# A change to a kernel

A Trainium2 kernel in Tile. Each change is traced through the code before it is run; then its result is given, and at the end why.

## The inputs

From the reference program:

~~~python
D_MODEL = 1024
BATCH = 1
SEQ = 1024
DEPTH = 1
HEAD_DIM = 64
Q_BLOCK = 128
RMS_EPS = 1e-6
NEG_INF = -1e30
FORCE_SCORE = 1e9
N_BUCKETS = 32
BUCKET_EXACT = 16
BUCKET_MAX_DIST = 2048
A_HEADS = 4
A_CMP_LEN = 32
A_CMP_STRIDE = 16
A_PHI_HIDDEN = 128
A_SEL_BLOCK = 64
A_SEL_TOPK = 16
A_WINDOW = 512
B_GROUPS = ((128, 1), (512, 4), (2048, 16))
B_HEADS_PER_GROUP = 2
B_HEADS = B_HEADS_PER_GROUP * len(B_GROUPS)
C_HEADS = 4
D_HEADS = 4
D_Q_LORA = 256
D_KV_LORA = 128
D_NOPE = 64
D_ROPE = 32
D_VDIM = 64
ROPE_THETA = 10000.0
D_FF = 2816
FFN_CONV_WIDTH = 3
N_BRANCHES = 4
IN_SPLITS = (
    A_HEADS * HEAD_DIM,
    6 * HEAD_DIM,
    3 * A_HEADS,
    3 * B_HEADS * HEAD_DIM,
    3 * C_HEADS * HEAD_DIM,
    C_HEADS,
    D_Q_LORA,
    D_KV_LORA,
    D_ROPE,
)
D_IN = sum(IN_SPLITS)
A_OUT = A_HEADS * HEAD_DIM
B_OUT = B_HEADS_PER_GROUP * HEAD_DIM
C_OUT = C_HEADS * HEAD_DIM
D_OUT = D_HEADS * D_VDIM
kernel_name = 'hybrid_nsa_dilated_fox_mla_block'
~~~

The reference program's inputs, by name, type and shape:

~~~text
x: float32 [1, 1024, 1024]
rel_bias_table: float32 [32, 10]
norm_attn_pre: float32 [1, 1024]
norm_attn_post: float32 [1, 1024]
norm_ffn_pre: float32 [1, 1024]
norm_ffn_post: float32 [1, 1024]
w_in: float32 [1, 1024, 2992]
nsa_cmp_pos: float32 [1, 32, 64]
nsa_phi_k_w1: float32 [1, 2048, 128]
nsa_phi_k_w2: float32 [1, 128, 64]
nsa_phi_v_w1: float32 [1, 2048, 128]
nsa_phi_v_w2: float32 [1, 128, 64]
fox_forget_bias: float32 [1, 4]
mla_q_norm: float32 [1, 256]
mla_kv_norm: float32 [1, 128]
mla_w_uq: float32 [1, 256, 384]
mla_w_ukv: float32 [1, 128, 512]
w_branch_a: float32 [1, 256, 1024]
w_branch_b: float32 [1, 128, 1024]
w_branch_c: float32 [1, 256, 1024]
w_branch_d: float32 [1, 256, 1024]
w_merge_gate: float32 [1, 4, 1024, 1024]
w_o: float32 [1, 1024, 1024]
ffn_w_up: float32 [1, 1024, 5632]
ffn_conv_w: float32 [1, 3, 5632]
ffn_conv_b: float32 [1, 5632]
ffn_w_down: float32 [1, 2816, 1024]
~~~

## The kernel

This version passes the check below. Parts that the changes do not touch are left out, as marked.

~~~python
import math
from contextlib import ExitStack
import numpy as np
import concourse.bass as bass
from concourse import mybir
F32 = mybir.dt.float32
F32R = mybir.dt.float32r
BF16 = mybir.dt.bfloat16
AF = mybir.ActivationFunctionType
ALU = mybir.AluOpType
PSUM = bass.MemoryType.PSUM
DRAM = bass.MemoryType.DRAM
D = 1024
S = 1024
KT = 8
FF = 2816
NJ = FF // 128
EPS = 1e-6
NEG = -1e30
CLAMP = 1e20
BIG = 3.0e38
ROWS = 10
NFILL = 7
TM = 432
FILL = [(br, m) for br in (1, 2) for m in reversed(range(8))][:NFILL]
LOW = 10 ** 6
BUFS = dict(qs=4, ks=4, kl=4, vs=2, vt=1, P=4, th=2, tl=2, bias=2, ot=2, fo=2, nm=8)
RLEN = 1920
def _buckets(dist):
    dist = np.maximum(dist, 0)
    d = np.maximum(dist, 1).astype(np.float64)
    large = 16 + np.floor(np.log(d / 16) / math.log(2048 / 16) * 16).astype(np.int64)
    return np.where(dist < 16, dist, np.minimum(large, 31))
# ... lines 34 to 65 left out
def body(tc, a, out):
    nc = tc.nc
    ctx = ExitStack()
    pool = lambda name, bufs=1, **kw: tc.tile_pool(name=name, bufs=bufs, **kw)
    A, V, G, T, SP = nc.scalar, nc.vector, nc.gpsimd, nc.tensor, nc.sync
    drp = ctx.enter_context(pool("drp", space=DRAM))
    rows_d = drp.tile([ROWS, RLEN], F32, name="rows_d")
    skew_d = [drp.tile([129 * 1281], F32, name=f"skew_d{i}") for i in range(6)]
    skew1_d = [drp.tile([65 * 516], F32, name=f"skew1_d{i}") for i in range(2)]
    skew2_d = [drp.tile([65 * 129], F32, name=f"skew2_d{i}") for i in range(2)]
    o_d = drp.tile([896, S], F32, name="o_d")
    act_d = [drp.tile([128, S], F32, name=f"act_d{j}") for j in range(NJ)]
    x1_d = drp.tile([S, D], F32, name="x1_d")
    st_d = drp.tile([S, 4], F32, name="st_d")
    gate_d = [drp.tile([128, S], F32, name=f"gate_d{i}") for i in range(len(FILL))]
    cp = ctx.enter_context(pool("const"))
    wp = ctx.enter_context(pool("wp"))
    hp = ctx.enter_context(pool("hp"))
    def big_tile(name, dt=F32R):
        return hp.tile([128, KT, 512], dt, name=name, tag="h", bufs=4)
    epst = cp.tile([128, 1], F32, name="epst")
    V.memset(epst, EPS)
    sqt = cp.tile([128, 1], F32, name="sqt")
    A.activation(sqt, epst, AF.Sqrt)
    miscc = cp.tile([128, 384], F32, name="miscc")
    ident, tri, ones = miscc[:, 0:128], miscc[:, 128:256], miscc[:, 256:384]
    def split_weights(hi, lo, raw, eng, scale):
        if scale == 1.0:
            A.copy(hi, raw)
            eng.tensor_tensor(lo, raw, hi.bitcast(F32), op=ALU.subtract)
        else:
            A.mul(hi, raw, scale)
            eng.tensor_scalar(raw, raw, scale, None, op0=ALU.mult)
            eng.tensor_tensor(lo, raw, hi.bitcast(F32), op=ALU.subtract)
    def load_weights(src, shape, pool_=None, scale=1.0, eng=None):
        pool_ = pool_ or wp
        raw = wp.tile([128] + shape, F32, name="wraw", tag="wraw", bufs=2)
        SP.dma_start(raw, src)
        hi = pool_.tile([128] + shape, F32R, name="whi", tag="whi", bufs=2)
        lo = pool_.tile([128] + shape, F32R, name="wlo", tag="wlo", bufs=2)
        split_weights(hi, lo, raw, eng or V, scale)
        return hi, lo
    def gemm(ps, lhs, rhs, kts, first=True, last=True):
        n = len(kts)
        for ii, kt in enumerate(kts):
            lh, ll = lhs(kt)
            rh, rl = rhs(kt)
            T.matmul(ps, lh, rh, start=first and ii == 0, stop=False)
            T.matmul(ps, lh, rl, start=False, stop=False)
            T.matmul(ps, ll, rh, start=False, stop=last and ii == n - 1)
    def row_rstd(rs, sums):
        A.activation(rs, sums, AF.Sqrt, bias=epst[:, 0:1], scale=1.0 / D)
        V.reciprocal(rs, rs)
    def gain_rows(i, pool_, **kw):
        g = pool_.tile([128, D], F32, name=f"grow{i}", **kw)
        SP.dma_start(g, bass.AP(tensor=a["gains"].tensor, offset=a["gains"].offset + i * D, ap=[[0, 128], [1, D]]))
        return g
    def to_features(src, psum, dst, b):
        hi, lo = dst
        c = slice(128 * b, 128 * b + 128)
        kh = 0
        while kh < KT:
            tp = psum("tp")
            n = tp.shape[1]
            for k in range(n):
                T.transpose(tp[:, k], src[:, 128 * (kh + k):128 * (kh + k) + 128], ident)
            A.copy(hi[:, kh:kh + n, c], tp)
            V.tensor_tensor(lo[:, kh:kh + n, c], tp, hi[:, kh:kh + n, c].bitcast(F32), op=ALU.subtract)
            kh += n
    H = [(big_tile(f"hh{hf}"), big_tile(f"hl{hf}")) for hf in range(2)]
    def h_half(hf):
        return lambda kt: (H[hf][0][:, kt], H[hf][1][:, kt])
    with ExitStack() as c1:
# ... lines 139 to 144 left out
        def bank(shape=(128, 512), dt=F32):
            return psd.tile(list(shape), dt, name="pd", tag="pd")
        def tile4(name, tag, shape=(128, S), dt=F32R):
            return ap.tile(list(shape), dt, name=name, tag=tag, bufs=BUFS[tag])
        def fill_tile(i):
            br, m = FILL[i]
            w = []
            for ch in range(2):
                raw = ap.tile([128, 4, 128], F32, name="fraw", tag="fraw", bufs=1)
                SP.dma_start(raw, a["wg"][br, m, :, 4 * ch:4 * ch + 4])
                fh = ap.tile([128, 4, 128], F32R, name="fh", tag="fh", bufs=2)
                fl = ap.tile([128, 4, 128], F32R, name="fl", tag="fl", bufs=2)
                split_weights(fh, fl, raw, G, 1.0)
                w += [(fh[:, k], fl[:, k]) for k in range(4)]
            for hf in range(2):
                ps = psf.tile([128, 512], F32, name="pf", tag="pf")
                with tc.high_priority(offset=-LOW):
                    gemm(ps, lambda k: w[k], h_half(hf), range(KT))
                t = ap.tile([128, 512], F32, name="ft", tag="ft", bufs=1)
                A.activation(t, ps, AF.Tanh, scale=0.5)
                A.dma_start(gate_d[i][:, 512 * hf:512 * hf + 512], t)
        fills = iter(range(len(FILL)))
        def fill():
            i = next(fills, None)
            if i is not None:
                fill_tile(i)
        def weights_tm(src):
            w = {}
            big = [ap.tile([128, 4, TM], F32R, name="w4", tag="vs", bufs=BUFS["vs"]) for _ in range(2)]
            for i in range(4):
                raw = wp.tile([128, 2, TM], F32, name="wraw", tag="wraw", bufs=2)
# ... lines 176 to 187 left out
        def load_x():
            b = len(xs)
            x = tile4(f"x{b}", "ks", (128, S), F32)
            SP.dma_start(x, a["x"][128 * b:128 * b + 128, :])
            xs.append(x)
# ... lines 193 to 198 left out
        latg = ap.tile([128, 3], F32, name="latg")
        SP.dma_start(latg, a["latg"])
        rot = ap.tile([128, 2, 8, 16], F32, name="rot")
        SP.dma_start(rot, a["rot"])
        kvn = (tile4("kvnhi", "kl"), tile4("kvnlo", "kl"))
        sm = ap.tile([128, 8, 48], F32, name="sm")
        tm = [tile4("tm", "bias" if i < 2 else "ot", (128, 2, TM), F32) for i in range(4)]
        for b in range(8):
            hn = tile4("hn", "P", (128, S), F32)
            rs = ap.tile([128, 2], F32, name="rs0", tag="rs0", bufs=2)
# ... lines 209 to 211 left out
            to_features(hn, lambda n: pst.tile([128, 4, 128], F32, name=n, tag="pt"), H[b // 4], b % 4)
# ... lines 213 to 216 left out
        cmf = ap.tile([128, 8, 64], F32, name="cmf", tag="th", bufs=BUFS["th"])
        SP.dma_start(cmf, a["cmpmask"])
        cmpmask = ap.tile([128, 8, 64], BF16, name="cmpmask")
        V.tensor_copy(cmpmask, cmf)
        dmf = ap.tile([128, 2, 384], F32, name="dmf", tag="bias", bufs=BUFS["bias"])
        SP.dma_start(dmf, a["diagmask"])
        masks = ap.tile([128, 2, 384], BF16, name="masks")
        V.tensor_copy(masks, dmf)
        dmask, wmask = masks[:, 0], masks[:, 1]
        idb = ap.tile([128, 128], BF16, name="idb")
        V.tensor_copy(idb, ident)
        def bias_tile():
            return ap.tile([128, 1152], F32, name="toep", tag="bias", bufs=BUFS["bias"])
        def toeplitz(row):
            t, src = bias_tile(), skew_d[row]
            SP.dma_start(t, bass.AP(tensor=src.tensor, offset=src.offset + 127, ap=[[1280, 128], [1, 1152]]))
            return t
        def project(src, scale=1.0):
            hi, lo = load_weights(src, [KT, 128], scale=scale, eng=G)
            for hf in range(2):
                ps = bank()
                gemm(ps, lambda kt: (hi[:, kt, :], lo[:, kt, :]), h_half(hf), range(KT))
                yield hf, ps
        def cs(hf):
            return slice(512 * hf, 512 * hf + 512)
        def permuted(ap_, hf, kind):
            if kind == "n":
                return ap_[:, cs(hf)]
            if kind == "u":
                return ap_.rearrange("p (r s i) -> p r s i", r=4, s=4)[:, :, :, 32 * hf:32 * hf + 32]
            return ap_.rearrange("p (r i s) -> p r s i", r=4, s=4)[:, :, :, 32 * hf:32 * hf + 32]
        def psin(ap_, kind):
            return ap_ if kind == "n" else ap_.rearrange("p (i s r) -> p r s i", r=4, s=4)
        def split(hi, lo, ps, kind):
            A.copy(hi, psin(ps, kind))
            lo_of(lo, hi, ps, kind)
        def lo_of(lo, hi, ps, kind):
            V.tensor_tensor(lo, psin(ps, kind), hi.bitcast(F32), op=ALU.subtract)
        def q_pair(src, kind="n"):
            qs = [ap.tile([128, S], F32R, name="qs", tag="qs", bufs=BUFS["qs"]) for _ in range(2)]
            for hf, ps in project(src, 0.125):
                split(permuted(qs[0][0:64], hf, kind), permuted(qs[0][64:128], hf, kind), ps[0:64], kind)
                split(permuted(qs[1][64:128], hf, kind), permuted(qs[1][0:64], hf, kind), ps[64:128], kind)
            return qs
        def k_pair(src, kind="n", shared=False):
            ks = [ap.tile([128, S], F32R, name="ks", tag="ks", bufs=BUFS["ks"]) for _ in range(2)]
            kl = [ap.tile([128, S], F32R, name="kl", tag="kl", bufs=BUFS["kl"]) for _ in range(2)]
            for hf, ps in project(src):
                for e in range(2):
                    pe = ps[64 * e:64 * e + 64]
                    for d in range(2):
                        A.copy(permuted(ks[e][64 * d:64 * d + 64], hf, kind), psin(pe, kind))
                    if shared:
                        for d in range(2):
                            lo_of(permuted(kl[e][64 * d:64 * d + 64], hf, kind),
                                  permuted(ks[e][64 * d:64 * d + 64], hf, kind), pe, kind)
                    else:
                        lo_of(permuted(kl[e][64 * e:64 * e + 64], hf, kind),
                              permuted(ks[e][64 * e:64 * e + 64], hf, kind), pe, kind)
            if not shared:
                for e in range(2):
                    o = 64 - 64 * e
                    G.tensor_copy(kl[e][o:o + 64], kl[e][64 * e:64 * e + 64].bitcast(F32))
            return ks, kl
        def v_pair(src, kind="n"):
            vt = ap.tile([128, S], F32, name="vt", tag="vt", bufs=BUFS["vt"])
            for hf, ps in project(src):
                A.copy(permuted(vt, hf, kind), psin(ps, kind))
            vs = ap.tile([128, 2, 8, 128], F32R, name="vs", tag="vs", bufs=BUFS["vs"])
            for hb in range(2):
                tp = pst.tile([128, 4, 2, 64], F32, name="vtp", tag="pt")
                for b in range(4):
                    c = (4 * hb + b) * 128
                    T.transpose(tp[:, b], vt[:, c:c + 128], ident)
                tv = tp.rearrange("p b h d -> p h b d")
                hi, lo = vs[:, :, 4 * hb:4 * hb + 4, 0:64], vs[:, :, 4 * hb:4 * hb + 4, 64:128]
                A.copy(hi, tv)
                V.tensor_tensor(lo, tv, hi.bitcast(F32), op=ALU.subtract)
            return vs
        def softmax_rows(chunks, clamp=BIG, stat=None, two=False, into=None):
            P = ap.tile([128, S], F32, name="P", tag="P", bufs=BUFS["P"]) if into is None else into
            nm = ap.tile([128, 8], F32, name="nm", tag="nm", bufs=BUFS["nm"])
            prev, c0 = clamp, 0
            for i, (passes, n, bias) in enumerate(chunks):
                ps = pss.tile([128, 512], F32, name="ps", tag="ps")
                for j, (l, r, at) in enumerate(passes):
                    w = r.shape[-1]
                    if two:
                        T.matmul(ps[:, at:at + w], l, r, start=j % 2 == 0, stop=j % 2 == 1)
                    else:
                        T.matmul(ps[:, at:at + w], l, r, start=j == 0, stop=j == len(passes) - 1)
                m = nm[:, i:i + 1] if stat is None or i < len(chunks) - 1 else stat[0]
                V.tensor_tensor_reduce(P[:, c0:c0 + n], ps[:, 0:n], bias, -1.0, prev, ALU.add, ALU.min,
                                       accum_out=m)
                prev = m
                c0 += n
            den = nm[:, 6:7] if stat is None else stat[1]
            A.activation(P[:, 0:c0], P[:, 0:c0], AF.Exp, bias=prev, scale=-1.0, accum_out=den)
            return P, c0, den, nm
        def normalize(P, n, den, nm, gate=None, guard=False):
            rc = nm[:, 7:8]
            if guard:
                V.tensor_scalar_max(den, den, 1e-30)
            V.reciprocal(rc, den)
            if gate is None:
                V.tensor_scalar(P[:, 0:n], P[:, 0:n], rc, None, op0=ALU.mult)
            else:
                V.tensor_scalar(P[:, 0:n], P[:, 0:n], rc, gate, op0=ALU.mult, op1=ALU.mult)
        def pv(pvt, P2, blocks, first, last):
            groups = [blocks[0:1]] if len(blocks) % 2 else []
            groups += [blocks[i:i + 2] for i in range(len(blocks) % 2, len(blocks), 2)]
            done = 0
            for bl in groups:
                kr = bl[0][1]
                slots = [(b, q) for b in range(len(bl)) for q in range(2)]
                holes = [x for x in slots if bl[x[0]][0][x[1]] is None]
                if len(bl) == 2 and holes in ([(1, 0)], [(0, 1)]):
                    slots = [(1, 0), (1, 1), (0, 0), (0, 1)]
                at = {x: i for i, x in enumerate(slots)}
                i0 = 1 if holes and at[holes[0]] == 0 else 0
                i1 = len(slots) - (1 if holes and i0 == 0 else 0)
                tp = pst.tile([128, 4, 128], F32, name="ptp", tag="pt")
                for x in slots[i0:i1]:
                    c = bl[x[0]][0][x[1]]
                    T.transpose(tp[0:kr, at[x]], P2[x[1]][:, c:c + kr], ident)
                th = ap.tile([128, 4, 128], F32R, name="th", tag="th", bufs=BUFS["th"])
                tl = ap.tile([128, 4, 128], F32R, name="tl", tag="tl", bufs=BUFS["tl"])
                for x in holes:
                    G.memset(th[:, at[x]].bitcast(F32), 0.0)
                    G.memset(tl[:, at[x]].bitcast(F32), 0.0)
                A.copy(th[0:kr, i0:i1], tp[0:kr, i0:i1])
                V.tensor_tensor(tl[0:kr, i0:i1], tp[0:kr, i0:i1], th[0:kr, i0:i1].bitcast(F32), op=ALU.subtract)
                for b, (_, _, vs) in enumerate(bl):
                    done += 1
                    fi, la = first and done == 1, last and done == len(blocks)
                    sl = slice(at[b, 0], at[b, 0] + 2)
                    ph = th[0:kr, sl].rearrange("p b k -> p (b k)")
                    pl = tl[0:kr, sl].rearrange("p b k -> p (b k)")
                    if not la:
                        T.matmul(pvt, vs, ph, start=fi, stop=False)
                    T.matmul(pvt[0:64], vs[:, 0:64], pl, start=False, stop=False)
                    if la:
                        T.matmul(pvt, vs, ph, start=False, stop=True)
        def fold(dst, pvt, e):
            tmp = ap.tile([128, 256], F32, name="fo", tag="fo", bufs=BUFS["fo"])
            o_, s_ = slice(64 * e, 64 * e + 64), slice(64 - 64 * e, 128 - 64 * e)
            V.tensor_copy(tmp[o_], pvt[s_])
            V.tensor_tensor(dst, pvt[o_], tmp[o_], op=ALU.add)
        def new_pv():
            return psv.tile([128, 256], F32, name="pvt", tag="pv")
        def q_passes(qs, ks, kl, qb, k0, n):
            q = slice(128 * qb, 128 * qb + 128)
            return [(qs[:, q], ks[:, k0:k0 + n], 0), (qs[:, q], kl[:, k0:k0 + n], 0)]
        def cuts(k0, k1):
            n = k1 - k0
            if n <= 512:
                return [(k0, n)]
            n1 = 256 if n - 256 <= 512 else 512
            return [(k0, n - n1), (k1 - n1, n1)]
        def causal_chunks(mk, qb, k0, k1, bias):
            o = 896 - 128 * qb
            return [(mk(qb, c, max(n, 256)), n, bias[:, o + c:o + c + n]) for c, n in cuts(k0, k1)]
        def causal_blocks(vs, k1, at=0):
            return [((at + 128 * b, at + 128 * b), 128, vs[:, b]) for b in range(k1 - 1)] + [
                ((None, at + 128 * (k1 - 1)), 128, vs[:, k1 - 1])]
        def new_ot():
            return ap.tile([128, S], F32, name="ot", tag="ot", bufs=BUFS["ot"])
        def rotate(x, n):
# ... lines 385 to 388 left out
            t = ap.tile([128, 4, 256], F32, name="rt", tag="P", bufs=BUFS["P"])
# ... lines 390 to 396 left out
        KC = ap.tile([128, 64], F32R, name="KC")
        KCL = ap.tile([128, 64], F32R, name="KCL")
        VC = ap.tile([128, 128], F32R, name="VC")
        kvc = ap.tile([128, S], F32, name="kvc", tag="vt", bufs=BUFS["vt"])
        for hf, ps in project(a["win"][0]):
            A.copy(kvc[:, cs(hf)], ps)
        blk = [tile4("blk", "vs", (128, 16, 2, 64), F32) for _ in range(2)]
        posT = ap.tile([128, 32], F32, name="posT")
# ... lines 405 to 409 left out
        w2 = ap.tile([128, 192], F32, name="w2")
# ... lines 411 to 422 left out
        lss = ap.tile([128, 2, 8], F32, name="lss")
        kinds = ((0, 128, [kvn], 2), (176, 256, qn, 0))
        for i, (c0, n, dst, gc) in enumerate(kinds):
            for b in range(8):
                sq = ap.tile([128, 256], F32, name="lsq", tag="fo", bufs=BUFS["fo"])
# ... lines 428 to 434 left out
        for i, (c0, n, dst, gc) in enumerate(kinds):
            for k in range(n // 128):
                for hb in range(2):
                    tp = pst.tile([128, 4, 128], F32, name="ltp", tag="pt")
# ... lines 439 to 446 left out
        raw = wp.tile([128, 512], F32, name="wraw", tag="wraw", bufs=2)
# ... lines 448 to 450 left out
        raw = wp.tile([128, 2, 384], F32, name="wraw", tag="wraw", bufs=2)
        SP.dma_start(raw, a["wuq"])
        split_weights(wq[0], wq[1], raw, G, 1.0)
        gate = ap.tile([128, 8, 12], F32, name="gate")
        A.activation(gate, sm[:, :, 32:44], AF.Tanh, scale=0.5)
        V.tensor_scalar(gate, gate, 1.0, 0.5, op0=ALU.add, op1=ALU.mult)
        fb = ap.tile([128, 4], F32, name="fb")
        SP.dma_start(fb, a["fbias"])
        z = ap.tile([128, 8, 4], F32, name="z")
        V.tensor_tensor(z, sm[:, :, 44:48], fb[:, None, :].to_broadcast([128, 8, 4]), op=ALU.add)
        zn = ap.tile([128, 8, 4], F32, name="zn")
        A.activation(zn, z, AF.Abs)
        A.activation(zn, zn, AF.Exp, scale=-1.0)
        A.activation(zn, zn, AF.Ln, bias=1.0)
        V.tensor_scalar(z, z, 0.0, None, op0=ALU.min)
        V.tensor_tensor(z, z, zn, op=ALU.subtract)
        cum = ap.tile([128, 8, 4], F32, name="cum")
        zf = z.rearrange("p b h -> p (b h)")
        pt1 = pst.tile([128, 64], F32, name="cumps", tag="pt")
        T.matmul(pt1[:, 0:32], tri, zf, start=True, stop=True)
        T.matmul(pt1[:, 32:64], ones, zf, start=True, stop=True)
        tot = ap.tile([128, 8, 4], F32, name="tot")
# ... lines 473 to 476 left out
        hx = ap.tile([128, 2, 64], F32, name="hx")
        ps = bank((128, 128))
# ... lines 479 to 481 left out
        V.tensor_copy(hx.rearrange("p d c -> p (d c)"), ps)
        hx = hx.rearrange("p d c -> p (d c)")
        u = ap.tile([128, 128], F32, name="u")
        V.tensor_tensor(u, hx, hx, op=ALU.mult)
        V.tensor_scalar(u, u, 0.044715, 1.0, op0=ALU.mult, op1=ALU.add)
        V.tensor_tensor(u, u, hx, op=ALU.mult)
        A.activation(u, u, AF.Tanh, scale=math.sqrt(2.0 / math.pi))
        V.scalar_tensor_tensor(u, u, 1.0, hx, op0=ALU.add, op1=ALU.mult)
        V.tensor_scalar(u, u, 0.5, None, op0=ALU.mult)
# ... lines 491 to 493 left out
        ps = bank()
# ... lines 495 to 497 left out
        ps = bank()
# ... lines 499 to 501 left out
        tab = ap.tile([32, ROWS], F32, name="tab")
        SP.dma_start(tab, a["tab"])
        for c in range(0, RLEN, 480):
            oh = ap.tile([32, 480], F32, name="oh", tag="th", bufs=BUFS["th"])
            SP.dma_start(oh, a["onehot"][:, c:c + 480])
            rsb = ap.tile([ROWS, 480], F32, name="rsb", tag="tl", bufs=BUFS["tl"])
# ... lines 508 to 511 left out
            A.dma_start(rows_d[:, c:c + 480], rsb)
        def skew(dst, row, c0, n, parts, pitch):
            A.dma_start(bass.AP(tensor=dst.tensor, offset=dst.offset, ap=[[pitch, parts], [1, n]]),
                         bass.AP(tensor=rows_d.tensor, offset=rows_d.offset + row * RLEN + c0, ap=[[0, parts], [1, n]]))
        fill()
        kn = [tile4("kn0", "P", dt=F32), tile4("kn1", "ot", dt=F32)]
        for pr in range(2):
# ... lines 519 to 546 left out
        for hb in range(2):
            tp = pst.tile([96, 512], F32, name="krp", tag="pt")
# ... lines 549 to 556 left out
        causal = bias_tile()
        SP.dma_start(causal, a["causal"])
        for pr in range(2):
            QD, KD = [], []
            for e in range(2):
# ... lines 562 to 573 left out
                for hb in range(2):
                    tp = pst.tile([96, 512], F32, name="qtp", tag="pt")
# ... lines 576 to 579 left out
                KD.append(kd)
                QD.append(qd)
            fill()
            ot = new_ot()
            for e in range(2):
                (qh, ql), (kh, kl_) = QD[e], KD[e]
                def mk(qb, k0, n):
                    q, k = slice(128 * qb, 128 * qb + 128), slice(k0, k0 + n)
                    return [(qh[0:96, q], kh[0:96, k], 0), (ql[0:96, q], kh[0:96, k], 0), (qh[0:96, q], kl_[0:96, k], 0)]
                for g in range(4):
                    pvt = new_pv()
                    P2 = []
                    for qb in (2 * g, 2 * g + 1):
                        P, n, den, nm = softmax_rows(causal_chunks(mk, qb, 0, 128 * qb + 128, causal))
                        normalize(P, n, den, nm)
                        P2.append(P)
                    pv(pvt, P2, causal_blocks(vd[pr][:, e], 2 * g + 2), True, True)
                    fold(ot[64 * e:64 * e + 64, 256 * g:256 * g + 256], pvt, e)
            A.dma_start(o_d[640 + 128 * pr:640 + 128 * pr + 128, :], ot)
        ks, kl = k_pair(a["win"][1], shared=True)
        va = v_pair(a["win"][2])
        for pr in range(2):
            qs = q_pair(a["win"][3 + pr])
            ot = new_ot()
            for e in range(2):
                h = 2 * pr + e
                fill()
                bias = toeplitz(h)
                for g in range(4):
# ... lines 609 to 618 left out
                    for qb in (2 * g, 2 * g + 1):
                        P = ap.tile([128, S], F32, name="P", tag="P", bufs=BUFS["P"])
# ... lines 621 to 631 left out
                    else:
                        k0 = 2 * g - 4
                        bl = [((64 + 128 * i if i < 5 else None, 64 + 128 * (i - 1) if i else None), 128, va[:, 1, k0 + i])
                              for i in range(6)]
                    pv(pvt, P2, [((0, 0), 128, VC)] + bl, False, True)
                    fold(ot[64 * e:64 * e + 64, 256 * g:256 * g + 256], pvt, e)
            A.dma_start(o_d[128 * pr:128 * pr + 128, :], ot)
        for pr in range(2):
            ks, kl = k_pair(a["win"][6 + 3 * pr])
            qs = q_pair(a["win"][5 + 3 * pr])
            vc = v_pair(a["win"][7 + 3 * pr])
            ot = new_ot()
            for e in range(2):
                h = 2 * pr + e
                fill()
                nck = ap.tile([128, S], F32, name="nck", tag="bias", bufs=BUFS["bias"])
                for hb in range(2):
                    tp = pst.tile([128, 4, 128], F32, name="ctp", tag="pt")
# ... lines 650 to 652 left out
                for g in range(4):
                    pvt = new_pv()
                    P2 = []
                    for qb in (2 * g, 2 * g + 1):
                        ch = []
                        for kk, n in cuts(0, 128 * qb + 128):
                            ps_ = q_passes(qs[e], ks[e], kl[e], qb, kk, max(n, 256))
                            if kk + n == 128 * qb + 128:
                                m0 = 0 if qb else 128
                                ps_.insert(1, (idb, dmask[:, m0:m0 + 256], max(n, 256) - 256))
                            ch.append((ps_, n, nck[:, kk:kk + n]))
                        P, n, den, nm = softmax_rows(ch)
                        normalize(P, n, den, nm)
                        P2.append(P)
                    pv(pvt, P2, causal_blocks(vc[:, e], 2 * g + 2), True, True)
                    fold(ot[64 * e:64 * e + 64, 256 * g:256 * g + 256], pvt, e)
            A.dma_start(o_d[384 + 128 * pr:384 + 128 * pr + 128, :], ot)
        st0 = ap.tile([128, 8, 2, 2], F32, name="st0")
        st1 = ap.tile([128, 8, 2, 2], F32, name="st1")
        ks, kl = k_pair(a["win"][12])
        qs = q_pair(a["win"][11])
        vb = v_pair(a["win"][13])
        ot0 = new_ot()
# ... lines 676 to 698 left out
        for e in range(2):
            bt = ap.tile([128, 2, 512], F32, name="bt", tag="bias", bufs=BUFS["bias"])
# ... lines 701 to 727 left out
        st1n = ap.tile([128, 8, 2, 2], F32, name="st1n")
# ... lines 729 to 731 left out
        mw = ap.tile([128, 4, 8, 2], F32, name="mw")
# ... lines 733 to 746 left out
        for hb in range(2):
            for i in (1, 2):
                tp = pst.tile([128, 4, 128], F32, name="wtp", tag="pt")
# ... lines 750 to 754 left out
                else:
                    V.tensor_tensor(permuted(ot1, hb, "u"), permuted(ot1, hb, "u"), psin(tv, "u"), op=ALU.mult)
                    o0 = psin(ot0[:, cs(hb)], "u")
                    V.tensor_tensor(o0, o0, permuted(ot1, hb, "u"), op=ALU.add)
        A.dma_start(o_d[256:384, :], ot0)
    hq = ctx.enter_context(pool("hq"))
    merged = [hq.tile([128, KT, 512], F32, name=f"mg{hf}", tag="g", bufs=2) for hf in range(2)]
    psq = ctx.enter_context(pool("psq", space=PSUM))
    def pq(name, tag="q"):
        return psq.tile([128, D], F32, name=name, tag=tag, bufs=2)
    wo = []
    def load_wo():
        k = len(wo)
        if k < 2:
            hi, lo = [hq.tile([128, D], F32R, name="wo" + h, tag="w0", bufs=4) for h in "hl"]
        else:
            if k == 2:
                wo_t[:] = [big_tile(f"wo{i}").rearrange("p (i k) t -> p i (k t)", k=2) for i in range(3)]
            hi, lo = [wo_t[h][:, k - 2] if k < 6 else wo_t[2][:, 2 * (k - 6) + h] for h in range(2)]
        raw = wp.tile([128, D], F32, name="wraw", tag={4: "whi", 5: "wlo"}.get(k, "wraw"), bufs=2)
        SP.dma_start(raw, a["wo"][128 * k:128 * k + 128, :])
        split_weights(hi, lo, raw, V, 1.0)
        wo.append((hi, lo))
    wo_t = []
    def merged_block(b, pool_):
        hf, c = b // 4, slice(128 * (b % 4), 128 * (b % 4) + 128)
        tags = ("whi", "wlo") if pool_ is wp else ("mh", "ml")
        mh, ml = [pool_.tile([128, KT, 128], F32R, name=n, tag=t, bufs=2) for n, t in zip(("mh", "ml"), tags)]
        for k in ((slice(0, 6), slice(6, 8)) if b == 0 else (slice(0, 8),)):
            A.mul(mh[:, k], merged[hf][:, k, c], 0.5)
            V.scalar_tensor_tensor(ml[:, k], merged[hf][:, k, c], 0.5, mh[:, k].bitcast(F32),
                                   op0=ALU.mult, op1=ALU.subtract)
        return mh, ml
    with pool("p2") as p2:
        branches = ((3, 640, 2), (0, 0, 2), (2, 384, 2), (1, 256, 1))
        O = {}
        for br, f0, nk in branches:
            for k in range(nk):
                raw = p2.tile([128, S], F32, name="oraw", tag="oraw", bufs=2)
                A.dma_start(raw, o_d[f0 + 128 * k:f0 + 128 * k + 128, :])
                oh = p2.tile([128, S], F32R, name=f"oh{br}{k}")
                ol = p2.tile([128, S], F32R, name=f"ol{br}{k}")
                split_weights(oh, ol, raw, V, 1.0)
                O[br, k] = oh, ol
        for m in range(KT):
            braw = p2.tile([128, 7, 128], F32, name="braw", tag="braw", bufs=1)
            SP.dma_start(braw, a["wbr"][m])
            bh = p2.tile([128, 7, 128], F32R, name="bh", tag="bh", bufs=1)
            bl = p2.tile([128, 7, 128], F32R, name="bl", tag="bl", bufs=1)
            split_weights(bh, bl, braw, V, 1.0)
            pgb = {}
            te = []
            for i in [i for i, f in enumerate(FILL) if f[1] == m]:
                for hf in range(2):
                    te.append(p2.tile([128, 512], F32, name="te", tag="te", bufs=2))
                    SP.dma_start(te[hf], gate_d[i][:, 512 * hf:512 * hf + 512])
            def gate(br):
                early = (br, m) in FILL
                if not early:
                    gh, gl = load_weights(a["wg"][br, m], [KT, 128])
                for hf in range(2):
                    pgb[br, hf] = pq("pgb", "qr"[hf])
                    if not early:
                        gemm(pgb[br, hf][:, 0:512], lambda k: (gh[:, k], gl[:, k]), h_half(hf), range(KT))
            def branch(br, f0, nk):
                early = (br, m) in FILL
                kt0 = f0 // 128
                for hf in range(2):
                    c = slice(512 * hf, 512 * hf + 512)
                    t = te[hf] if early else p2.tile([128, 512], F32, name="tg", tag="tg", bufs=2)
                    pg, pb = pgb[br, hf][:, 0:512], pgb[br, hf][:, 512:1024]
                    gemm(pb, lambda k: (bh[:, kt0 + k], bl[:, kt0 + k]),
                         lambda k: (O[br, k][0][:, c], O[br, k][1][:, c]), range(nk))
# ... lines 828 to 845 left out
    def operand(t):
        return t[:, 0:4], t[:, 4:8]
    B = {"11": None, "21": operand(hs.tile([128, KT, 512], F32R, name="b21"))}
    with pool("p3") as p3:
        def put(jobs):
            tp = pq("tp", "r").rearrange("p (k t) -> p k t", k=KT)
            for i, (src, _, _) in enumerate(jobs):
                for k in range(4):
                    T.transpose(tp[:, 4 * i + k], src[:, 128 * k:128 * k + 128], ident)
            for i, (_, name, b) in enumerate(jobs):
                hi, lo = [t[:, :, 128 * b:128 * b + 128] for t in B[name]]
                A.copy(hi, tp[:, 4 * i:4 * i + 4])
                V.tensor_tensor(lo, tp[:, 4 * i:4 * i + 4], hi.bitcast(F32), op=ALU.subtract)
        ys = []
        lo_f, hi_f = slice(0, 512), slice(512, 1024)
        def sums_1(b, e1, e2):
            y, z = ys[b], ys[b - 4]
            e1.tensor_tensor(z[:, lo_f], y[:, lo_f], z[:, lo_f], op=ALU.subtract)
            e2.tensor_tensor(y[:, lo_f], y[:, hi_f], y[:, lo_f], op=ALU.subtract)
        def sums_2(b, e):
            y, z = ys[b], ys[b - 4]
            e.tensor_tensor(y[:, hi_f], y[:, hi_f], z[:, lo_f], op=ALU.subtract)
            e.tensor_tensor(z[:, hi_f], z[:, hi_f], y[:, hi_f], op=ALU.subtract)
        for b in range(8):
# ... lines 870 to 877 left out
            x = p3.tile([128, D], F32, name="xt", tag="xt", bufs=2)
# ... lines 879 to 892 left out
            if b == 4:
                B["22"] = operand(hq.tile([128, KT, 512], F32R, name="b22", tag="g", bufs=2))
# ... lines 895 to 898 left out
            y = p3.tile([128, D], F32, name=f"y{b}")
            sq = p3.tile([128, D], F32, name="sq", tag="sq", bufs=1)
            rs = p3.tile([128, 4], F32, name="rs", tag="rs", bufs=4)
# ... lines 902 to 913 left out
        def raw_pair(j):
            if j not in raws and j < NJ:
                raws[j] = []
                for s in range(2):
                    raw = wp.tile([128, 2, 512], F32, name="wraw", tag=("wraw", "whi", "wlo")[j % 3], bufs=2)
                    SP.dma_start(raw, a["wup"][2 * j + s].rearrange("p (h k) m -> p h (k m)", h=2))
                    raws[j].append(raw)
            return raws[j]
        def split_set(j, name, src, slot, eng):
            t = slot()
            A.copy(t[:, 0], src)
            eng.tensor_tensor(t[:, 1], src, t[:, 0].bitcast(F32), op=ALU.subtract)
            sets[j, name] = t
        def first_sets(j, slot):
            raw_g, _ = raw_pair(j)
            split_set(j, "A11", raw_g[:, 0], slot, V)
            split_set(j, "A12", raw_g[:, 1], slot, V)
        def low(j, name):
            return sets[j, name][:, 1].bitcast(F32)
        def sum_sets(j, slot, temps):
            (g1_, g2_), (v1, v2) = [(r[:, 0], r[:, 1]) for r in raw_pair(j)]
            s1, s2, s4 = temps
            G.tensor_tensor(s1, v1, v2, op=ALU.add)
            G.tensor_tensor(s2, s1, g1_, op=ALU.subtract)
            split_set(j, "S2", s2, slot, G)
            G.tensor_tensor(v1, g1_, v1, op=ALU.subtract)
            split_set(j, "S3", v1, slot, G)
            split_set(j, "S1", s1, slot, G)
            G.tensor_tensor(s4, g2_, s2, op=ALU.subtract)
            split_set(j, "S4", s4, slot, G)
        def product(ps, j, aname, bname):
            t, (bh, bl) = sets[j, aname], B[bname]
            gemm(ps, lambda k: (t[:, 0, 128 * k:128 * k + 128], t[:, 1, 128 * k:128 * k + 128]),
                 lambda k: (bh[:, k], bl[:, k]), range(4))
        def head(j):
            X[j] = pq("px")
            product(X[j][:, lo_f], j, "A11", "11")
            product(X[j][:, hi_f], j, "A12", "21")
        slot_wp = lambda: wp.tile([128, 2, 512], F32R, name="aset", tag="wlo", bufs=2)
        slot_w0 = lambda: hq.tile([128, 2, 512], F32R, name="aset", tag="w0", bufs=4)
        first_sets(0, slot_wp)
        raw_pair(1)
        B["4"] = operand(hq.tile([128, KT, 512], F32R, name="t4", tag="g", bufs=2))
# ... lines 957 to 961 left out
        first_sets(1, lambda: p3.tile([128, 2, 512], F32R, name="aset", tag="mh", bufs=2))
# ... lines 963 to 966 left out
        t = [p3.tile([128, 2, 512], F32, name="sums", tag="ml", bufs=2) for _ in range(2)]
# ... lines 968 to 976 left out
    with pool("p4") as p4:
        slot_p4 = lambda: p4.tile([128, 2, 512], F32R, name="aset", tag="as", bufs=8)
        cw = p4.tile([128, 2 * NJ, 4], F32, name="cw")
        SP.dma_start(cw, a["convw"])
        def part(name):
            return p4.tile([128, 512], F32, name=name, tag="part", bufs=6)
        def conv(c, j, s):
            w = cw[:, 2 * j + s]
            o = hq.tile([128, S], F32, name="o", tag="w0", bufs=4)
            A.activation(o, c[:, 2:S + 2], AF.Identity, bias=w[:, 3:4], scale=w[:, 2:3])
            V.scalar_tensor_tensor(o, c[:, 1:S + 1], w[:, 1:2], o, op0=ALU.mult, op1=ALU.add)
            V.scalar_tensor_tensor(o, c[:, 0:S], w[:, 0:1], o, op0=ALU.mult, op1=ALU.add)
            return o
        def c_tile():
            c = p4.tile([128, 2 + S], F32, name="c", tag="c", bufs=3)
            G.memset(c[:, 0:2], 0.0)
            return c
# ... lines 994 to 997 left out
            def add(dst, ps, other):
                V.tensor_tensor(dst, ps, other, op=ALU.add)
# ... lines 1000 to 1017 left out
        for j in range(NJ):
            if j + 1 < NJ:
                if j:
                    first_sets(j + 1, slot_p4)
                sum_sets(j + 1, slot_p4, [p4.tile([128, 512], F32, name="sums", tag="sums", bufs=4) for _ in range(3)])
# ... lines 1023 to 1029 left out
        SP.dma_start(g3, bass.AP(tensor=a["gains"].tensor, offset=a["gains"].offset + 3 * D, ap=[[0, 128], [1, D]]))
        for hf in range(2):
            ps = [pq("pk", "qr"[b % 2]) for b in range(4)]
            def part_(js, b, n):
                c, w = slice(128 * b, 128 * b + 128), halves[n]
                for j, (wh, wl), (ah, al) in js:
                    st, sp = j == 0, j == NJ - 1
                    T.matmul(ps[b][:, w], ah[:, c], wh[:, w], start=st, stop=False)
                    T.matmul(ps[b][:, w], ah[:, c], wl[:, w], start=False, stop=False)
                    T.matmul(ps[b][:, w], al[:, c], wh[:, w], start=False, stop=sp)
            last = 2 if hf == 0 else 4
            rest = []
            for j in range(NJ):
                if hf == 1 and j == NJ - last:
                    wl4 = [big_tile("wl4").rearrange("p (i k) t -> p i (k t)", k=2) for _ in range(2)]
                raw = wp.tile([128, D], F32, name="wraw", tag=("wraw", "whi")[j % 2], bufs=2)
                SP.dma_start(raw, a["wdn"][128 * j:128 * j + 128, :])
                at = wp.tile([128, 512], F32, name="at", tag="wlo", bufs=2)
# ... lines 1048 to 1063 left out
            for b in range(4):
                t = 512 * hf + 128 * b
                x = hq.tile([128, D], F32, name="xt", tag="w0", bufs=4)
# ... lines 1067 to 1069 left out
                y = hq.tile([128, D], F32, name="y", tag="w0", bufs=4)
                sq = p4.tile([128, S + 2], F32, name="sq", tag="c", bufs=3)
                rs = p4.tile([128, 4], F32, name="rs", tag="rs", bufs=4)
# ... lines 1073 to 1092 left out
    win = f("w_in")
# ... lines 1094 to 1101 left out
    r["win"] = np.stack([ktile(win[:, c]) for c in tiles])
# ... lines 1103 to 1125 left out
def kernel(**inputs):
# ... lines 1127 to 1131 left out
    aps = {k: nc.dram_tensor("in_" + k, v.shape, mybir.dt.from_np(v.dtype), kind="ExternalInput").ap()
           for k, v in arrays.items()}
    out = nc.dram_tensor("out_0", (D, S), F32, kind="ExternalOutput").ap()
# ... lines 1135 to 1139 left out
~~~

## The check

Each version is built for the chip and then run in the instruction-level simulator with its race detector on. The run must end, and the outputs must be finite and agree with the reference within bounds. A version can fail by a data race, a semaphore race, a deadlock, NaN or inf, wrong values, a read of memory that it has not written, or a refusal by the build. The simulator fills memory that was never written with NaN and refuses most reads of bytes that still belong to an earlier tile. Tile gives a tile its slot at its first write; tiles of one tag take their slots in the order in which the code first writes them, while other ready work may be reordered; a deadlock over slots is found when the kernel is built.

## Change 1, to the kernel above

~~~diff
--- before.py
+++ after.py
@@ -20,7 +20,7 @@
 CLAMP = 1e20
 BIG = 3.0e38
 ROWS = 10
-NFILL = 7
+NFILL = 12
 TM = 432
 FILL = [(br, m) for br in (1, 2) for m in reversed(range(8))][:NFILL]
 LOW = 10 ** 6
@@ -73,7 +73,7 @@
     skew_d = [drp.tile([129 * 1281], F32, name=f"skew_d{i}") for i in range(6)]
     skew1_d = [drp.tile([65 * 516], F32, name=f"skew1_d{i}") for i in range(2)]
     skew2_d = [drp.tile([65 * 129], F32, name=f"skew2_d{i}") for i in range(2)]
-    o_d = drp.tile([896, S], F32, name="o_d")
+    o_d = drp.tile([2, 896, S], F32, name="o_d")
     act_d = [drp.tile([128, S], F32, name=f"act_d{j}") for j in range(NJ)]
     x1_d = drp.tile([S, D], F32, name="x1_d")
     st_d = drp.tile([S, 4], F32, name="st_d")
@@ -88,6 +88,7 @@
     sqt = cp.tile([128, 1], F32, name="sqt")
     A.activation(sqt, epst, AF.Sqrt)
     miscc = cp.tile([128, 384], F32, name="miscc")
+    dens = cp.tile([128, 8, 8], F32, name="dens")
     ident, tri, ones = miscc[:, 0:128], miscc[:, 128:256], miscc[:, 256:384]
     def split_weights(hi, lo, raw, eng, scale):
         if scale == 1.0:
@@ -258,25 +259,17 @@
                 split(permuted(qs[0][0:64], hf, kind), permuted(qs[0][64:128], hf, kind), ps[0:64], kind)
                 split(permuted(qs[1][64:128], hf, kind), permuted(qs[1][0:64], hf, kind), ps[64:128], kind)
             return qs
-        def k_pair(src, kind="n", shared=False):
+        def k_pair(src, kind="n"):
             ks = [ap.tile([128, S], F32R, name="ks", tag="ks", bufs=BUFS["ks"]) for _ in range(2)]
             kl = [ap.tile([128, S], F32R, name="kl", tag="kl", bufs=BUFS["kl"]) for _ in range(2)]
             for hf, ps in project(src):
-                for e in range(2):
-                    pe = ps[64 * e:64 * e + 64]
-                    for d in range(2):
-                        A.copy(permuted(ks[e][64 * d:64 * d + 64], hf, kind), psin(pe, kind))
-                    if shared:
-                        for d in range(2):
-                            lo_of(permuted(kl[e][64 * d:64 * d + 64], hf, kind),
-                                  permuted(ks[e][64 * d:64 * d + 64], hf, kind), pe, kind)
-                    else:
-                        lo_of(permuted(kl[e][64 * e:64 * e + 64], hf, kind),
-                              permuted(ks[e][64 * e:64 * e + 64], hf, kind), pe, kind)
-            if not shared:
-                for e in range(2):
-                    o = 64 - 64 * e
-                    G.tensor_copy(kl[e][o:o + 64], kl[e][64 * e:64 * e + 64].bitcast(F32))
+                hi, lo = permuted(ks[0], hf, kind), permuted(kl[0], hf, kind)
+                A.copy(hi, psin(ps, kind))
+                lo_of(lo, hi, ps, kind)
+            for t in (ks, kl):
+                for d in range(2):
+                    SP.dma_start(t[1][64 * d:64 * d + 64], t[0][64:128])
+                SP.dma_start(t[0][64:128], t[0][0:64])
             return ks, kl
         def v_pair(src, kind="n"):
             vt = ap.tile([128, S], F32, name="vt", tag="vt", bufs=BUFS["vt"])
@@ -293,7 +286,7 @@
                 A.copy(hi, tv)
                 V.tensor_tensor(lo, tv, hi.bitcast(F32), op=ALU.subtract)
             return vs
-        def softmax_rows(chunks, clamp=BIG, stat=None, two=False, into=None):
+        def softmax_rows(chunks, clamp=BIG, stat=None, two=False, into=None, den=None):
             P = ap.tile([128, S], F32, name="P", tag="P", bufs=BUFS["P"]) if into is None else into
             nm = ap.tile([128, 8], F32, name="nm", tag="nm", bufs=BUFS["nm"])
             prev, c0 = clamp, 0
@@ -310,18 +303,16 @@
                                        accum_out=m)
                 prev = m
                 c0 += n
-            den = nm[:, 6:7] if stat is None else stat[1]
+            if den is None:
+                den = nm[:, 6:7] if stat is None else stat[1]
             A.activation(P[:, 0:c0], P[:, 0:c0], AF.Exp, bias=prev, scale=-1.0, accum_out=den)
             return P, c0, den, nm
-        def normalize(P, n, den, nm, gate=None, guard=False):
+        def normalize(P, n, den, nm, gate, guard=False):
             rc = nm[:, 7:8]
             if guard:
                 V.tensor_scalar_max(den, den, 1e-30)
             V.reciprocal(rc, den)
-            if gate is None:
-                V.tensor_scalar(P[:, 0:n], P[:, 0:n], rc, None, op0=ALU.mult)
-            else:
-                V.tensor_scalar(P[:, 0:n], P[:, 0:n], rc, gate, op0=ALU.mult, op1=ALU.mult)
+            V.tensor_scalar(P[:, 0:n], P[:, 0:n], rc, gate, op0=ALU.mult, op1=ALU.mult)
         def pv(pvt, P2, blocks, first, last):
             groups = [blocks[0:1]] if len(blocks) % 2 else []
             groups += [blocks[i:i + 2] for i in range(len(blocks) % 2, len(blocks), 2)]
@@ -364,6 +355,9 @@
             V.tensor_tensor(dst, pvt[o_], tmp[o_], op=ALU.add)
         def new_pv():
             return psv.tile([128, 256], F32, name="pvt", tag="pv")
+        def keep(row, ot):
+            for d in range(2):
+                A.dma_start(o_d[d, row:row + 64, :], ot[64 * d:64 * d + 64])
         def q_passes(qs, ks, kl, qb, k0, n):
             q = slice(128 * qb, 128 * qb + 128)
             return [(qs[:, q], ks[:, k0:k0 + n], 0), (qs[:, q], kl[:, k0:k0 + n], 0)]
@@ -474,14 +468,14 @@
         for b in range(1, 8):
             V.tensor_tensor(tot[:, b], pt1[:, 32 + 4 * b - 4:32 + 4 * b], tot[:, b - 1], op=ALU.add)
         V.tensor_tensor(cum.rearrange("p b h -> p (b h)"), pt1[:, 0:32], tot.rearrange("p b h -> p (b h)"), op=ALU.add)
-        hx = ap.tile([128, 2, 64], F32, name="hx")
+        hx = ap.tile([128, 2, 64], F32, name="hx", tag="th", bufs=BUFS["th"])
         ps = bank((128, 128))
         for l in range(32):
             T.matmul(ps, w1[l // 8][:, l % 8], blk[l // 16][:, l % 16].rearrange("p d c -> p (d c)"),
                      start=l == 0, stop=l == 31)
         V.tensor_copy(hx.rearrange("p d c -> p (d c)"), ps)
         hx = hx.rearrange("p d c -> p (d c)")
-        u = ap.tile([128, 128], F32, name="u")
+        u = ap.tile([128, 128], F32, name="u", tag="tl", bufs=BUFS["tl"])
         V.tensor_tensor(u, hx, hx, op=ALU.mult)
         V.tensor_scalar(u, u, 0.044715, 1.0, op0=ALU.mult, op1=ALU.add)
         V.tensor_tensor(u, u, hx, op=ALU.mult)
@@ -579,9 +573,9 @@
                     split(qd[0][0:96, cs(hb)], qd[1][0:96, cs(hb)], tp, "n")
                 KD.append(kd)
                 QD.append(qd)
-            fill()
-            ot = new_ot()
             for e in range(2):
+                fill()
+                ot = new_ot()
                 (qh, ql), (kh, kl_) = QD[e], KD[e]
                 def mk(qb, k0, n):
                     q, k = slice(128 * qb, 128 * qb + 128), slice(k0, k0 + n)
@@ -590,20 +584,19 @@
                     pvt = new_pv()
                     P2 = []
                     for qb in (2 * g, 2 * g + 1):
-                        P, n, den, nm = softmax_rows(causal_chunks(mk, qb, 0, 128 * qb + 128, causal))
-                        normalize(P, n, den, nm)
-                        P2.append(P)
+                        P2.append(softmax_rows(causal_chunks(mk, qb, 0, 128 * qb + 128, causal),
+                                               den=dens[:, qb, 4 + 2 * pr + e:5 + 2 * pr + e])[0])
                     pv(pvt, P2, causal_blocks(vd[pr][:, e], 2 * g + 2), True, True)
-                    fold(ot[64 * e:64 * e + 64, 256 * g:256 * g + 256], pvt, e)
-            A.dma_start(o_d[640 + 128 * pr:640 + 128 * pr + 128, :], ot)
-        ks, kl = k_pair(a["win"][1], shared=True)
+                    A.copy(ot[:, 256 * g:256 * g + 256], pvt)
+                keep(640 + 128 * pr + 64 * e, ot)
+        ks, kl = k_pair(a["win"][1])
         va = v_pair(a["win"][2])
         for pr in range(2):
             qs = q_pair(a["win"][3 + pr])
-            ot = new_ot()
             for e in range(2):
                 h = 2 * pr + e
                 fill()
+                ot = new_ot()
                 bias = toeplitz(h)
                 for g in range(4):
                     pvt = new_pv()
@@ -634,16 +627,16 @@
                         bl = [((64 + 128 * i if i < 5 else None, 64 + 128 * (i - 1) if i else None), 128, va[:, 1, k0 + i])
                               for i in range(6)]
                     pv(pvt, P2, [((0, 0), 128, VC)] + bl, False, True)
-                    fold(ot[64 * e:64 * e + 64, 256 * g:256 * g + 256], pvt, e)
-            A.dma_start(o_d[128 * pr:128 * pr + 128, :], ot)
+                    A.copy(ot[:, 256 * g:256 * g + 256], pvt)
+                keep(128 * pr + 64 * e, ot)
         for pr in range(2):
             ks, kl = k_pair(a["win"][6 + 3 * pr])
             qs = q_pair(a["win"][5 + 3 * pr])
             vc = v_pair(a["win"][7 + 3 * pr])
-            ot = new_ot()
             for e in range(2):
                 h = 2 * pr + e
                 fill()
+                ot = new_ot()
                 nck = ap.tile([128, S], F32, name="nck", tag="bias", bufs=BUFS["bias"])
                 for hb in range(2):
                     tp = pst.tile([128, 4, 128], F32, name="ctp", tag="pt")
@@ -661,12 +654,11 @@
                                 m0 = 0 if qb else 128
                                 ps_.insert(1, (idb, dmask[:, m0:m0 + 256], max(n, 256) - 256))
                             ch.append((ps_, n, nck[:, kk:kk + n]))
-                        P, n, den, nm = softmax_rows(ch)
-                        normalize(P, n, den, nm)
-                        P2.append(P)
+                        P2.append(softmax_rows(ch, den=dens[:, qb, h:h + 1])[0])
                     pv(pvt, P2, causal_blocks(vc[:, e], 2 * g + 2), True, True)
-                    fold(ot[64 * e:64 * e + 64, 256 * g:256 * g + 256], pvt, e)
-            A.dma_start(o_d[384 + 128 * pr:384 + 128 * pr + 128, :], ot)
+                    A.copy(ot[:, 256 * g:256 * g + 256], pvt)
+                keep(384 + 128 * pr + 64 * e, ot)
+        V.reciprocal(dens, dens)
         st0 = ap.tile([128, 8, 2, 2], F32, name="st0")
         st1 = ap.tile([128, 8, 2, 2], F32, name="st1")
         ks, kl = k_pair(a["win"][12])
@@ -756,7 +748,7 @@
                     V.tensor_tensor(permuted(ot1, hb, "u"), permuted(ot1, hb, "u"), psin(tv, "u"), op=ALU.mult)
                     o0 = psin(ot0[:, cs(hb)], "u")
                     V.tensor_tensor(o0, o0, permuted(ot1, hb, "u"), op=ALU.add)
-        A.dma_start(o_d[256:384, :], ot0)
+        A.dma_start(o_d[0, 256:384, :], ot0)
     hq = ctx.enter_context(pool("hq"))
     merged = [hq.tile([128, KT, 512], F32, name=f"mg{hf}", tag="g", bufs=2) for hf in range(2)]
     psq = ctx.enter_context(pool("psq", space=PSUM))
@@ -790,8 +782,20 @@
         O = {}
         for br, f0, nk in branches:
             for k in range(nk):
+                r = slice(f0 + 128 * k, f0 + 128 * k + 128)
                 raw = p2.tile([128, S], F32, name="oraw", tag="oraw", bufs=2)
-                A.dma_start(raw, o_d[f0 + 128 * k:f0 + 128 * k + 128, :])
+                A.dma_start(raw, o_d[0, r, :])
+                if br != 1:
+                    raw2 = p2.tile([128, S], F32, name="oraw", tag="oraw", bufs=2)
+                    A.dma_start(raw2, o_d[1, r, :])
+                    V.tensor_tensor(raw, raw, raw2, op=ALU.add)
+                if br > 1:
+                    h = 4 * (br - 2) + 2 * k
+                    tp = pq("rcp", "qr"[k])
+                    for b in range(8):
+                        T.transpose(tp[:, 128 * b:128 * b + 128],
+                                    dens[:, b, h:h + 2].unsqueeze(2).to_broadcast([128, 2, 64]), ident)
+                    V.tensor_tensor(raw, raw, tp, op=ALU.mult)
                 oh = p2.tile([128, S], F32R, name=f"oh{br}{k}")
                 ol = p2.tile([128, S], F32R, name=f"ol{br}{k}")
                 split_weights(oh, ol, raw, V, 1.0)
@@ -802,17 +806,15 @@
             bh = p2.tile([128, 7, 128], F32R, name="bh", tag="bh", bufs=1)
             bl = p2.tile([128, 7, 128], F32R, name="bl", tag="bl", bufs=1)
             split_weights(bh, bl, braw, V, 1.0)
-            pgb = {}
-            te = []
-            for i in [i for i, f in enumerate(FILL) if f[1] == m]:
-                for hf in range(2):
-                    te.append(p2.tile([128, 512], F32, name="te", tag="te", bufs=2))
-                    SP.dma_start(te[hf], gate_d[i][:, 512 * hf:512 * hf + 512])
+            pgb, tg = {}, {}
             def gate(br):
                 early = (br, m) in FILL
                 if not early:
                     gh, gl = load_weights(a["wg"][br, m], [KT, 128])
                 for hf in range(2):
+                    tg[br, hf] = p2.tile([128, 512], F32, name="tg", tag="tg", bufs=4)
+                    if early:
+                        SP.dma_start(tg[br, hf], gate_d[FILL.index((br, m))][:, 512 * hf:512 * hf + 512])
                     pgb[br, hf] = pq("pgb", "qr"[hf])
                     if not early:
                         gemm(pgb[br, hf][:, 0:512], lambda k: (gh[:, k], gl[:, k]), h_half(hf), range(KT))
@@ -821,7 +823,7 @@
                 kt0 = f0 // 128
                 for hf in range(2):
                     c = slice(512 * hf, 512 * hf + 512)
-                    t = te[hf] if early else p2.tile([128, 512], F32, name="tg", tag="tg", bufs=2)
+                    t = tg[br, hf]
                     pg, pb = pgb[br, hf][:, 0:512], pgb[br, hf][:, 512:1024]
                     gemm(pb, lambda k: (bh[:, kt0 + k], bl[:, kt0 + k]),
                          lambda k: (O[br, k][0][:, c], O[br, k][1][:, c]), range(nk))
~~~

### Trace

1. The diff in order.
- `NFILL = 12`: `FILL`, `gate_d` and the number of early gate tiles grow.
- `o_d` becomes `[2, 896, S]` in DRAM.
- `dens`, `[128, 8, 8]` F32, 256 B a partition, is added in `cp`.
- `k_pair` loses `shared`, writes only `ks[0]` and `kl[0]` from PSUM, and fills the other halves by six `SP.dma_start`.
- `softmax_rows` takes `den=`; `normalize` always takes a gate.
- `keep` is new: two stores of 64 rows.
- `hx` and `u` move to tags `th` and `tl`.
- The D, A and C loops take one `ot` per head, copy `pvt` whole, and drop `fold`; D and C drop `normalize`.
- `V.reciprocal(dens, dens)` is added; the `ot0` store goes to `o_d[0, 256:384]`.
- The second phase adds `raw2` and the `rcp` transposes in PSUM tags `q` and `r`.
- `te` is folded into tag `tg` with `bufs=4`.

2. `NFILL`. `FILL` is (1,7) down to (1,0), then (2,7) to (2,4): 12 entries. Printed `fill()` calls: one before `kn`, four in D (2 pairs, 2 heads), four in A, four in C, which is 13. The thirteenth finds `next(fills, None)` empty. All 12 `gate_d[i]` are written before the second phase. `FILL.index((br, m))` is used only when `early`, so the index exists.

3. `o_d`. Rows stored: D `640 + 128*pr + 64*e` gives 640, 704, 768, 832; A 0 to 192; C 384 to 576; each for d = 0 and 1. B stores plane 0, rows 256 to 383. Reads: for br 3, 0 and 2 both planes, for br 1 plane 0 only, by `if br != 1`. Every byte read has a writer, and Tile tracks the DRAM tile.

4. `k_pair` values. Does each half hold the right head? `ps` rows 0 to 63 are head 0, rows 64 to 127 head 1. The copy gives `t[0]` = [h0, h1]. For d = 0 and 1, `t[1][64*d:64*d+64]` receives `t[0][64:128]`, so `t[1]` = [h1, h1]. Then `t[0][64:128]` receives `t[0][0:64]`, so `t[0]` = [h0, h0]. The overwrite of rows 64 to 127 comes after two reads of them in program order, and Tile's WAR tracking makes it wait for those DMAs' completion. For the shared A keys the former code also kept head e in both halves, so the values agree. `permuted(ks[0], hf, kind)` works on 128 partitions as on 64.

5. `k_pair` operands. Is the DMA legal on its engine? The lines are `ks = [ap.tile([128, S], F32R, ...)]`, `kl` likewise F32R, and `SP.dma_start(t[1][64 * d:64 * d + 64], t[0][64:128])`. No operand is bitcast. The first trip has t = `ks`, d = 0: destination `ks[1][0:64]`, F32R; source `ks[0][64:128]`, F32R. The Trainium skill's DMA page says a float32r source is read as float32, so a float32r destination always casts, that casting during DMA belongs to SWDGE (GpSimd) only, and that the split is enforced at build time. `SP` is `nc.sync`, an HWDGE issuer. So this instruction asks a cast of a queue that cannot do it.

6. Does any line take the cast away? The printed loads all put bytes in F32 tiles: `raw` in `load_weights`, `x`, `fraw`, `latg`; F32R tiles are filled through `A.copy` or `tensor_tensor`. The removed block used `G.tensor_copy(kl[e][o:o + 64], kl[e][...].bitcast(F32))`, a compute instruction whose output rounding is a normal write. Nothing bitcasts `t[0]` or `t[1]` in the new lines. `k_pair(a["win"][1])` is called unconditionally after D, again for both C pairs and at `a["win"][12]`, so the line is reached while the kernel is built. The suspicion follows through to a refusal.

7. `dens`. D writes `dens[:, qb, 4+2*pr+e]`, columns 4 to 7; C writes `dens[:, qb, h]`, columns 0 to 3; qb runs 0 to 7. All 64 columns are written as `accum_out` before `V.reciprocal`. Each row's minimum of the negated score is the Exp bias, so the largest exponent is 0 and a sum is at least about 1: no division by zero. P is then unnormalized and finite, and the linear PV product can be scaled later.

8. `pvt`. `vs` has 64 hi and 64 lo columns, so `pvt[0:64]` is the hi part (plus the P-low product) and `pvt[64:128]` the V-low part. `A.copy` takes all 128 rows, `keep` puts rows 0 to 63 in plane 0 and 64 to 127 in plane 1, and `raw + raw2` sums them. This equals `fold`. `ot` has two slots; each head's stores release one.

9. `rcp`. For br = 3, h = 4 + 2*k; for br = 2, h = 2*k. `dens[:, b, h:h+2]` broadcast to `[128, 2, 64]` is 128 free columns; its transpose puts head h on rows 0 to 63 and h+1 on 64 to 127, query 128*b + p in the column. `tp` is 4 KiB, two banks; each transpose of 128 fp32 columns is 512 B and stays in one bank. `V.tensor_tensor(raw, raw, tp)` has one PSUM input, which the PSUM rule permits.

10. `oraw`. Per item at most `raw` and `raw2` are live on two slots; the sum frees `raw2` and `split_weights` frees `raw`. There is no cycle.

11. `hx`, `u`. 512 B each fit the 2048 B slots of `th` and `tl`; `oh` and `rsb` come later in code order. The last reader of `u` lies in lines 491 to 501, partly unseen; the printed order shows no crossing.

12. `tg`. Four slots of 2 KiB replace `te` and `tg`, two each, at the same space. `gate` allots two per branch. How `gate` and `branch` interleave is left out; four slots allow one branch ahead. In the non-early case the tile's writer is in the left-out lines of `branch`.

13. `normalize(..., gate, ...)`: the printed callers without a gate are gone; any others are in left-out lines.

14. Weighing. The layout, denominators and slots hold up as far as printed. The one fault is in `k_pair`: an F32R destination on an SP DMA, certain on every schedule because it is met during building. The forecast is a refusal by the build.

Verdict before the run: the build refuses it (chance of passing: 8 in 100).

### Result

The version was refused by the build.

~~~text
ValueError: only gpsimd can initiate dmas that cast (dtypes that differ, or float32r to float32r), but attempted to cast in_=AP(tensor=Tile(name='ks_2518', shape=VecI64([128, 1024]), dtype=dt.float32r, base_partition=0, manual_sbuf_range=None, manual_base_name=None, donated_from=None), offset=65536, ap=[[1024, 64], [1, 1024]], const_val=None, runtime_checks=(), dep_tracking_offset=None) to out=AP(tensor=Tile(name='ks_2519', shape=VecI64([128, 1024]), dtype=dt.float32r, base_partition=0, manual_sbuf_range=None, manual_base_name=None, donated_from=None), offset=0, ap=[[1024, 64], [1, 1024]], const_val=None, runtime_checks=(), dep_tracking_offset=None)
  line 1138, in kernel: body(tc, aps, out)
  line 592, in body: ks, kl = k_pair(a["win"][1])
  line 271, in k_pair: SP.dma_start(t[1][64 * d:64 * d + 64], t[0][64:128])
~~~

## Trying a fix

Steps 5 and 6 found this. The message's `ks_2518` is `t[0]` and `ks_2519` is `t[1]`, both float32r; offset 65536 is 64 rows of 1024, so `t[0][64:128]`, and offset 0 is `t[1][0:64]` at d = 0. The last `SP.dma_start` of the loop has the same slip.

~~~diff
--- before.py
+++ after.py
@@ -269,6 +269,6 @@
             for t in (ks, kl):
                 for d in range(2):
-                    SP.dma_start(t[1][64 * d:64 * d + 64], t[0][64:128])
-                SP.dma_start(t[0][64:128], t[0][0:64])
+                    SP.dma_start(t[1][64 * d:64 * d + 64].bitcast(F32), t[0][64:128].bitcast(F32))
+                SP.dma_start(t[0][64:128].bitcast(F32), t[0][0:64].bitcast(F32))
             return ks, kl
         def v_pair(src, kind="n"):
~~~

With F32 on both sides each DMA is a plain byte copy, which `SP` may issue. The bytes were rounded when `A.copy` and `lo_of` wrote F32R, so the matmuls read the same values. `G.memset(th[:, at[x]].bitcast(F32), 0.0)` already writes F32R tiles through such a view. The remaining risks are a check on producers of F32R operands that treats DMAs otherwise, and a slot or space fault in left-out lines; neither shows in the printed code. Chance of passing: 82 in 100.

The patched version was refused by the build.

~~~text
AssertionError: matmul: the stationary operand (lhsT) lowers to [[64, 128], [1, 2], [0, 64]], which must be a [K, M] pattern with exactly one free dimension (got 3 dims including the partition dim); slice or rearrange lhsT so its free dims merge (the compiler back end: "RHS AP can only have one free dimension")
  line 1138, in kernel: body(tc, aps, out)
  line 796, in body: T.transpose(tp[:, 128 * b:128 * b + 128],
~~~

### A second try, on top of the first

The float32r refusal is gone: the build passed `k_pair` and reached the second phase, where a fault that the first one hid now shows. The transposed operand is the stationary one. `dens` has rows of 64 elements, so `dens[:, b, h:h + 2].unsqueeze(2).to_broadcast([128, 2, 64])` is `[64, 128], [1, 2], [0, 64]`: the partitions, two neighbouring columns, and 64 repeats of each. Steps 1 and 0 cannot merge into one free dimension, and the message allows exactly one. Change 1 added this line; step 9 counted its 128 columns and missed their pattern. The other printed transposes take plain slices. This repair lays the repeats out in SBUF and transposes 128 contiguous columns. The slot that `raw2` gives up after the sum has the required 4 KiB, so tag `oraw` serves without more space.

~~~diff
--- before.py
+++ after.py
@@ -792,8 +792,10 @@
                 if br > 1:
                     h = 4 * (br - 2) + 2 * k
+                    rep = p2.tile([128, S], F32, name="rep", tag="oraw", bufs=2)
+                    V.tensor_copy(rep.rearrange("p (b h d) -> p b h d", b=8, h=2),
+                                  dens[:, :, h:h + 2].unsqueeze(3).to_broadcast([128, 8, 2, 64]))
                     tp = pq("rcp", "qr"[k])
                     for b in range(8):
-                        T.transpose(tp[:, 128 * b:128 * b + 128],
-                                    dens[:, b, h:h + 2].unsqueeze(2).to_broadcast([128, 2, 64]), ident)
+                        T.transpose(tp[:, 128 * b:128 * b + 128], rep[:, 128 * b:128 * b + 128], ident)
                     V.tensor_tensor(raw, raw, tp, op=ALU.mult)
                 oh = p2.tile([128, S], F32R, name=f"oh{br}{k}")
~~~

Each transpose now reads 128 contiguous columns, one free dimension, with the same values. `rep` is written after `raw` and `raw2` and needs only the slot that the sum frees, while `raw` stays live on the other; the next items wait for the transposes and the split, so no cycle forms. The copy has three free dimensions. The risks are a refusal of that copy's broadcast view and a third fault in the phases not yet built, such as the `tg` slots or the space total. Chance of passing: 80 in 100.

The patched version passed the check.

The run confirms that the patched version passes the build and the simulator check; it was not run on a chip. The patch cures both refusals and keeps the whole change. The `rep` hunk ran only together with the bitcasts. The first try's list of remaining risks was incomplete: the broadcast transpose that the build refused next is in printed code, and the list did not name it.

## Why change 1 failed

The Trainium skill's DMA page gives the first rule: a float32r destination always casts, even from float32r, and casts belong to GpSimd's queue. Before the change these halves were written by compute instructions, `A.copy`, `lo_of` and `G.tensor_copy`, so no DMA wrote an F32R tile there. Their contents are already rounded, so copying the bytes needs no conversion.

The second rule comes from the build: the stationary operand of a plain matmul (no `DoubleRow`), which is the transposed operand of `T.transpose`, may have only one free dimension after merging. Two adjacent columns, each repeated, need two. Before the change D and C were scaled by `normalize` with a per-partition scalar, so no broadcast of the denominators had to be transposed.

On a chip. The build refuses this version, so no program exists and nothing reaches a chip.

The trace in hindsight. The forecast of a refusal was right. Step 5 decided it, naming the very instruction and trip, and step 6 found no bitcast that takes the cast away. Step 6 is too narrow in one detail: F32R tiles are also filled by other compute instructions, such as `A.mul(hi, raw, scale)` in `split_weights`, but none of these is a DMA, so its conclusion stands. The count in step 7 holds: columns 4 to 7 from D and 0 to 3 from C, for eight `qb`, are 64.

Step 9 placed the heads and queries correctly but did not ask whether the broadcast view is a legal stationary operand, and the first try's run showed that it is not. Step 14's "The one fault is in `k_pair`" is therefore false: the first refusal hid a second. Steps 11, 12 and 13 rested partly on left-out lines and said so. The patched version passed with `dens`, the whole copy of `pvt` and the slots of tag `tg` as the change set them, so the check found no fault in them.

To carry over. When compute copies are replaced by DMAs, check the dtype of both tiles: a float32r destination counts as a cast even from float32r, and only GpSimd may issue a cast. A view of the destination as F32 removes it when the source is F32; with a float32r source the dtypes would still differ, so the source needs the view too, and the patch views both sides so. When a view is the stationary operand of a plain matmul (no `DoubleRow`) or is transposed on TensorE, count its free dimensions after merging: there may be only one. A refusal by the build shows only the first fault that the build meets.
